# Reordering of prefetches, PSUM bank use and tail work across the mixer, routing and expert phases

A Trainium2 kernel in raw Bass, reviewed for correctness before it was run.

## The reference

~~~python
import math
import jax, jax.numpy as jnp
from jax import lax
import numpy as np
D_MODEL = 1024
BATCH = 1
SEQ = 256
DEPTH = 4
N_MIXERS = 3
N_A = (DEPTH + 2) // 3
N_B = (DEPTH + 1) // 3
N_C = DEPTH // 3
CONV_WIDTH = 3
RET_HEADS = 4
RET_DK = D_MODEL // RET_HEADS
RET_DV = 2 * RET_DK
RET_VDIM = RET_HEADS * RET_DV
RET_CHUNK = 128
ROPE_BASE = 10000.0
SGU_HALF = 3 * D_MODEL
SGU_GROUPS = 4
SGU_GD = SGU_HALF // SGU_GROUPS
SGU_CHUNK = 128
N_EXPERTS = 16
N_GROUPS = 4
EXPERTS_PER_GROUP = N_EXPERTS // N_GROUPS
TOP_K = 2
D_EXPERT = D_MODEL // 2
PLE_DIM = 256
ALPHA = (2 * DEPTH) ** 0.25
BETA = (8 * DEPTH) ** -0.25
LN_EPS = 1e-5
kernel_name = "hybrid_conv_retention_sgu_moe_deepnorm"
def _layer_norm(x, g, b):
    xf = x.astype(jnp.float32)
    mu = jnp.mean(xf, axis=-1, keepdims=True)
    xc = xf - mu
    var = jnp.mean(xc * xc, axis=-1, keepdims=True)
    return (xc * lax.rsqrt(var + LN_EPS) * g + b).astype(x.dtype)
def _short_conv_mixer(x, w_in, conv_w, w_out):
    bch = x @ w_in
    b_gate, c_gate, h = jnp.split(bch, 3, axis=-1)
    z = c_gate * h
    zc = lax.conv_general_dilated(
        z, conv_w[:, None, :].astype(z.dtype),
        window_strides=(1,), padding=[(CONV_WIDTH - 1, 0)],
        dimension_numbers=("NWC", "WIO", "NWC"),
        feature_group_count=D_MODEL)
    return (b_gate * zc) @ w_out
def _rotary(t, cos, sin):
    t1, t2 = jnp.split(t, 2, axis=-1)
    return jnp.concatenate([t1 * cos - t2 * sin, t2 * cos + t1 * sin], axis=-1)
def _retention_mixer(x, w_in, w_out):
    bsz, seq, _ = x.shape
    n_chunks = seq // RET_CHUNK
    proj = x @ w_in
    q, k, v, g = jnp.split(proj, [D_MODEL, 2 * D_MODEL, 2 * D_MODEL + RET_VDIM], axis=-1)
    q = q.astype(jnp.float32).reshape(bsz, seq, RET_HEADS, RET_DK)
    k = k.astype(jnp.float32).reshape(bsz, seq, RET_HEADS, RET_DK) * (RET_DK ** -0.5)
    v = v.astype(jnp.float32).reshape(bsz, seq, RET_HEADS, RET_DV)
    pos = jnp.arange(seq, dtype=jnp.float32)
    inv_freq = 1.0 / (ROPE_BASE ** jnp.linspace(0.0, 1.0, RET_DK // 2, dtype=jnp.float32))
    ang = pos[:, None] * inv_freq[None, :]
    cos = jnp.cos(ang)[:, None, :]
    sin = jnp.sin(ang)[:, None, :]
    q = _rotary(q, cos, sin)
    k = _rotary(k, cos, sin)
    def to_chunks(t):
        return t.reshape(bsz, n_chunks, RET_CHUNK, RET_HEADS, -1).transpose(1, 0, 3, 2, 4)
    qc, kc, vc = to_chunks(q), to_chunks(k), to_chunks(v)
    log_gamma = jnp.log(1.0 - 2.0 ** (-5.0 - jnp.arange(RET_HEADS, dtype=jnp.float32)))
    idx = jnp.arange(RET_CHUNK, dtype=jnp.float32)
    diff = idx[:, None] - idx[None, :]
    decay_mask = jnp.where(diff >= 0,
                           jnp.exp(log_gamma[:, None, None] * jnp.maximum(diff, 0.0)), 0.0)
    q_decay = jnp.exp(log_gamma[:, None] * (idx[None, :] + 1.0))
    k_decay = jnp.exp(log_gamma[:, None] * (RET_CHUNK - 1.0 - idx[None, :]))
    chunk_decay = jnp.exp(log_gamma * RET_CHUNK)
    scores = jnp.einsum("nbhcd,nbhsd->nbhcs", qc, kc) * decay_mask[None, None]
    inner = jnp.einsum("nbhcs,nbhse->nbhce", scores, vc)
    def step(state, inp):
        q_i, k_i, v_i = inp
        cross = jnp.einsum("bhcd,bhde->bhce", q_i, state) * q_decay[None, :, :, None]
        state = state * chunk_decay[None, :, None, None] + jnp.einsum(
            "bhcd,bhce->bhde", k_i * k_decay[None, :, :, None], v_i)
        return state, cross
    state0 = jnp.zeros((bsz, RET_HEADS, RET_DK, RET_DV), jnp.float32)
    _, cross = lax.scan(step, state0, (qc, kc, vc))
    o = (inner + cross).transpose(1, 0, 3, 2, 4).reshape(bsz, seq, RET_HEADS, RET_DV)
    mu = jnp.mean(o, axis=-1, keepdims=True)
    oc = o - mu
    o = oc * lax.rsqrt(jnp.mean(oc * oc, axis=-1, keepdims=True) + LN_EPS)
    o = o.reshape(bsz, seq, RET_VDIM).astype(x.dtype)
    return (jax.nn.silu(g) * o) @ w_out
def _sgu_mixer(x, w_in, ln_g, ln_b, w_s, b_s, w_out):
    bsz, seq, _ = x.shape
    n_chunks = seq // SGU_CHUNK
    z = jax.nn.gelu(x @ w_in, approximate=False)
    u, v = jnp.split(z, 2, axis=-1)
    v = _layer_norm(v, ln_g, ln_b).reshape(bsz, n_chunks, SGU_CHUNK, SGU_GROUPS, SGU_GD)
    causal = jnp.tril(jnp.ones((SGU_CHUNK, SGU_CHUNK), w_s.dtype))
    ws = w_s * causal[None]
    vs = jnp.einsum("gts,bnsgd->bntgd", ws, v) + b_s.T[None, None, :, :, None]
    return (u * vs.reshape(bsz, seq, SGU_HALF)) @ w_out
def _moe(h, router_w, router_b, w_gate, w_up, w_down):
    bsz, seq, d = h.shape
    hf = h.reshape(bsz * seq, d)
    scores = jax.nn.sigmoid((hf @ router_w).astype(jnp.float32))
    sel = scores + router_b.astype(jnp.float32)
    grp = lax.top_k(sel.reshape(-1, N_GROUPS, EXPERTS_PER_GROUP), 2)[0].sum(-1)
    g_idx = jnp.argmax(grp, axis=-1)
    in_group = (jnp.arange(N_EXPERTS) // EXPERTS_PER_GROUP)[None, :] == g_idx[:, None]
    _, e_idx = lax.top_k(jnp.where(in_group, sel, -jnp.inf), TOP_K)
    w = jnp.take_along_axis(scores, e_idx, axis=-1)
    w = w / jnp.sum(w, axis=-1, keepdims=True)
    combine = jnp.sum(jax.nn.one_hot(e_idx, N_EXPERTS, dtype=jnp.float32) * w[..., None],
                      axis=1).astype(h.dtype)
    y = jnp.zeros_like(hf)
    for e in range(N_EXPERTS):
        he = jax.nn.silu(hf @ w_gate[e]) * (hf @ w_up[e])
        y = y + combine[:, e:e + 1] * (he @ w_down[e])
    return y.reshape(bsz, seq, d)
def setup_inputs(seed: int = 0) -> dict:
    key = jax.random.key(seed)
    ks = jax.random.split(key, 24)
    def nrm(k, shape, scale):
        return jax.random.normal(k, shape, jnp.float32) * scale
    return {
        "x": nrm(ks[0], (BATCH, SEQ, D_MODEL), 1.0),
        "p": nrm(ks[1], (DEPTH, BATCH, SEQ, PLE_DIM), 1.0),
        "a_w_in": nrm(ks[2], (N_A, D_MODEL, 3 * D_MODEL), D_MODEL ** -0.5),
        "a_conv_w": nrm(ks[3], (N_A, CONV_WIDTH, D_MODEL), CONV_WIDTH ** -0.5),
        "a_w_out": nrm(ks[4], (N_A, D_MODEL, D_MODEL), D_MODEL ** -0.5 * BETA),
        "b_w_in": nrm(ks[5], (N_B, D_MODEL, 2 * D_MODEL + 2 * RET_VDIM), D_MODEL ** -0.5),
        "b_w_out": nrm(ks[6], (N_B, RET_VDIM, D_MODEL), RET_VDIM ** -0.5 * BETA),
        "c_w_in": nrm(ks[7], (N_C, D_MODEL, 2 * SGU_HALF), D_MODEL ** -0.5),
        "c_ln_g": 1.0 + nrm(ks[8], (N_C, SGU_HALF), 0.02),
        "c_ln_b": nrm(ks[9], (N_C, SGU_HALF), 0.02),
        "c_w_s": nrm(ks[10], (N_C, SGU_GROUPS, SGU_CHUNK, SGU_CHUNK), 0.5 * SGU_CHUNK ** -0.5),
        "c_b_s": 1.0 + nrm(ks[11], (N_C, SGU_GROUPS, SGU_CHUNK), 0.1),
        "c_w_out": nrm(ks[12], (N_C, SGU_HALF, D_MODEL), SGU_HALF ** -0.5 * BETA),
        "router_w": nrm(ks[13], (D_MODEL, N_EXPERTS), D_MODEL ** -0.5),
        "router_b": nrm(ks[14], (N_EXPERTS,), 0.01),
        "moe_w_gate": nrm(ks[15], (DEPTH, N_EXPERTS, D_MODEL, D_EXPERT), D_MODEL ** -0.5),
        "moe_w_up": nrm(ks[16], (DEPTH, N_EXPERTS, D_MODEL, D_EXPERT), D_MODEL ** -0.5),
        "moe_w_down": nrm(ks[17], (DEPTH, N_EXPERTS, D_EXPERT, D_MODEL), D_EXPERT ** -0.5 * BETA),
        "ln_g": 1.0 + nrm(ks[18], (DEPTH, 2, D_MODEL), 0.02),
        "ln_b": nrm(ks[19], (DEPTH, 2, D_MODEL), 0.02),
        "ple_w_proj": nrm(ks[20], (DEPTH, PLE_DIM, D_MODEL), PLE_DIM ** -0.5),
        "ple_w_gate": nrm(ks[21], (DEPTH, D_MODEL, D_MODEL), D_MODEL ** -0.5),
        "ple_b_gate": nrm(ks[22], (DEPTH, D_MODEL), 0.02),
    }
def reference(x, p, a_w_in, a_conv_w, a_w_out, b_w_in, b_w_out, c_w_in, c_ln_g, c_ln_b,
              c_w_s, c_b_s, c_w_out, router_w, router_b, moe_w_gate, moe_w_up, moe_w_down,
              ln_g, ln_b, ple_w_proj, ple_w_gate, ple_b_gate):
    for i in range(DEPTH):
        mixer, slot = i % N_MIXERS, i // N_MIXERS
        if mixer == 0:
            mix = _short_conv_mixer(x, a_w_in[slot], a_conv_w[slot], a_w_out[slot])
        elif mixer == 1:
            mix = _retention_mixer(x, b_w_in[slot], b_w_out[slot])
        else:
            mix = _sgu_mixer(x, c_w_in[slot], c_ln_g[slot], c_ln_b[slot],
                             c_w_s[slot], c_b_s[slot], c_w_out[slot])
        x = _layer_norm(ALPHA * x + mix, ln_g[i, 0], ln_b[i, 0])
        ffn = _moe(x, router_w, router_b, moe_w_gate[i], moe_w_up[i], moe_w_down[i])
        x = _layer_norm(ALPHA * x + ffn, ln_g[i, 1], ln_b[i, 1])
        emb = p[i] @ ple_w_proj[i]
        gate = jax.nn.sigmoid(x @ ple_w_gate[i] + ple_b_gate[i])
        x = x + gate * emb
    return x
_drawn_inputs = setup_inputs
def setup_inputs(seed=0):
    import zlib
    import numpy as np
    out = dict(_drawn_inputs(seed))
    spreads = {}
    factors = {'c_ln_g': 26.394, 'c_ln_b': 22.346, 'ple_b_gate': 3.499}
    for name, (base, spread) in spreads.items():
        noise = np.random.default_rng([zlib.crc32(name.encode()), seed]).standard_normal(out[name].shape)
        drawn = base * np.exp(spread * noise) if base else spread * noise
        out[name] = __import__('jax').numpy.asarray(drawn.astype(out[name].dtype))
    for name, factor in factors.items():
        out[name] = (out[name] * factor).astype(out[name].dtype)
    return out
~~~

## The kernel before

This version passed the check below.

Parts that the change does not touch are left out, as marked.

~~~python
import numpy as np
import concourse.bass as bass
from concourse import mybir
from contextlib import ExitStack
P = 128
D = 1024
SEQ = 256
T = SEQ // P
DEPTH = 4
KD = D // P
NB = 512
HEADS, DK, DV = 4, 256, 512
VD = HEADS * DV
SGU, SGROUPS = 3 * D, 4
SGD = SGU // SGROUPS
SVB = SGD // 2
NE, NG = 16, 4
FE = D // 2
PLE = 256
ALPHA = float((2 * DEPTH) ** 0.25)
LN_EPS = 1e-5
RING = 6
HIGH = 4
SLOT = 4 * NB
HALF = 64
PAIRS = NE // 2
PAIR_SLOTS = 12
EXPERT_SLOTS = PAIRS * PAIR_SLOTS
ROUNDS = SEQ // HALF - 1
MIXER_SLOTS = {0: (2 * 3 * D // NB, 4), 1: (2 * (2 * D + 2 * VD) // NB, 2 * VD // NB),
# ... lines 31 to 49 left out
RAW_OF, HIGH_OF = dense_places()
# ... lines 51 to 68 left out
STREAM = expert_stream()
AT = {job: k for k, job in enumerate(STREAM)}
ROW = {"gate": 0, "up": 4, "down": 8}
EARLY_K, LATE_K, LAST_K = 3, 9, 10
WHOLE = 2
QUICK = 4
LATER = range(3, 7)
BEHIND = [{8: 1, 9: 1, 10: 1, 11: 1, 12: 1, 13: 1, **more} for more in ({14: 2, 15: 3}, {27: 3, 31: 1}, {27: 2, 31: 2, 35: 1})]
# ... lines 77 to 150 left out
def build(nc, A, out):
    F = mybir.dt.float32
    FR = mybir.dt.float32r
    I32 = mybir.dt.int32
    ALU = mybir.AluOpType
    ACT = mybir.ActivationFunctionType
    X = mybir.AxisListType.X
    starts = slot_starts()
    ctx = ExitStack()
    with ctx:
        def sb(name, *shape, dt=F):
            return ctx.enter_context(nc.sbuf_tensor(name, [P, *shape], dt))
        def sem(name):
            return ctx.enter_context(nc.semaphore(name))
        WORK = 18432
        RAW, HI = WORK, WORK + RING * SLOT
        EMB = HI + HIGH * SLOT
        XT = EMB + T * D
        NORM = XT + 2 * KD * SEQ
        BIAS = NORM + 2 * D
        ARENA = BIAS + SLOT
# ... lines 172 to 223 left out
        psum = ctx.enter_context(nc.psum_tensor("psum", [P, 8, NB], F))
# ... lines 225 to 247 left out
        EX = 6 * SLOT
# ... lines 249 to 332 left out
        OVER = {"tensor": ["xg0", "xg1", "gate", "up", "place", "turn", "down", "put"],
# ... lines 334 to 357 left out
        def wait_block(eng, L, b, t, tile0):
            if t == 0:
                eng.wait_ge(tile0, b + 1)
            else:
                eng.wait_ge(weights_used, starts[L][0] + 2 * (b + 1))
        def wait_rows(eng, L, t, tile0, count, end):
            if t == 0:
                eng.wait_ge(tile0, count)
            else:
                eng.wait_ge(weights_used, end)
        def group_jobs(q):
            if q:
# ... lines 370 to 378 left out
        def _(sp):
            def load(n):
# ... lines 381 to 384 left out
                elif m is not None:
                    sp.wait_ge(weights_used, m + 1)
                sp.dma_start(raw[:, at, :], A["slots"][n]).then_inc(slot_full[at], 16)
            def load_x(t):
                sp.dma_start(x[:, t, :], A["x"][0, t * P:(t + 1) * P, :]).then_inc(s_x[t], 16)
            def wait_place(L, k):
# ... lines 391 to 395 left out
                elif kind == "raw":
                    sp.wait_ge(weights_used, max(m for m in range(n + 1) if RAW_OF[m] == i) + 1)
                elif kind == "high":
                    sp.wait_ge(weights_used, max(m for m in range(n) if HIGH_OF[m] == i) + 1)
                elif kind == "bias":
                    sp.wait_ge(x_tile_ready, 6 * L)
                elif kind == "spare":
                    if L:
                        sp.wait_ge(experts_used, last_use(L - 1, ("spare", i)))
                elif kind == "norm":
                    sp.wait_ge(x_tile_ready, 6 * L + 2)
                elif kind == "x":
                    sp.wait_ge(x_lo_ready, T * (L + 1))
                elif kind == "xg":
                    sp.wait_ge(weights_used, starts[L][0] + MIXER_SLOTS[L % 3][0])
                elif kind == "y":
                    sp.wait_ge(weights_used, n)
                elif kind == "emb":
                    sp.wait_ge(weights_used, n + 1)
                elif L % 3 == 0 and i < 3:
                    sp.wait_ge(mt_in_psum[L], (4, 4, 8)[i])
# ... lines 417 to 422 left out
                elif L % 3 == 1 and i == 1:
                    sp.wait_ge(weights_used, n)
                else:
                    sp.wait_ge(weights_used, starts[L][0] + 28)
            def load_expert(L, k):
                p, part, i = STREAM[k]
# ... lines 429 to 478 left out
        def _(pool):
            nc.gpsimd.memset(ones[:, :], 1.0).then_inc(s_ones, 1)
            pool.wait_ge(slot_full[RAW_OF[1]], 16)
            pool.dma_start(p_in, A["p"][0, 0].rearrange("(t p) d -> p t d", p=P)).then_inc(p_loaded, 16)
            rows = [0]
            def spread(tile, ready, count):
                nc.gpsimd.partition_broadcast(tile, tile[0:1]).then_inc(ready, count)
            def load_norm(L, i):
                for a, name in enumerate(("ln_g", "ln_b")):
                    pool.dma_start(ln_par[0:1, a, :], A[name][L, i].unsqueeze(0)).then_inc(norm_row, 16)
                rows[0] += 32
                pool.wait_ge(norm_row, rows[0])
                spread(ln_par[:, :, :].rearrange("p a n -> p (a n)"), lnp_loaded, 32)
            pool.wait_ge(weights_used, 4)
            load_norm(0, 0)
            for L in range(DEPTH):
                if L % 3 == 2:
                    pool.wait_ge(x_tile_ready, 6 * L - 1)
                    pool.dma_start(sgu_w, A["c_w_s"][0].rearrange("g t s -> t g s")).then_inc(sw_loaded, 16)
                if L:
                    pool.wait_ge(x_tile_ready, 6 * L)
                    pool.dma_start(p_in, A["p"][L, 0].rearrange("(t p) d -> p t d", p=P)).then_inc(p_loaded, 16)
                if L % 3 == 1:
                    pool.dma_start(rot, A["rotary"]).then_inc(b_loaded, 16)
                    pool.dma_start(decay, A["decay"]).then_inc(b_loaded, 16)
                if L % 3 == 2:
                    for a, name in enumerate(("c_ln_g", "c_ln_b")):
                        pool.dma_start(c_ln[0:1, a, :], A[name][0].unsqueeze(0)).then_inc(gate_norm_row, 16)
                    pool.wait_ge(gate_norm_row, 32)
                    spread(c_ln[:, :, :].rearrange("p a n -> p (a n)"), c_loaded, 32)
                pool.wait_ge(experts_used, last_use(L, ("norm", 0)))
                load_norm(L, 1)
                pool.wait_ge(experts_used, last_use(L, ("bias", 0)))
                pool.dma_start(bgate[0:1, :], A["ple_b_gate"][L].unsqueeze(0)).then_inc(bias_row, 16)
                pool.wait_ge(bias_row, 16 * (L + 1))
                spread(bgate[:, :], bg_loaded, 16)
                if L + 1 < DEPTH:
                    pool.wait_ge(x_tile_ready, 6 * L + 4)
                    load_norm(L + 1, 0)
        @block.tensor
        def _(pe):
            mm = nc.tensor.matmul
            def quarters(n):
                return (w_hi[:, HIGH_OF[n], :].rearrange("p (j n) -> p j n", j=4),
                        w_lo[:, RAW_OF[n], :].rearrange("p (j n) -> p j n", j=4))
            def slot(n):
                pe.wait_ge(lo_ready, split_count(n))
                return quarters(n)
            def product(out, lhs, rhs, start, stop):
                mm(out, lhs[0], rhs[0], start=start, stop=False)
                mm(out, lhs[0], rhs[1], start=False, stop=False)
                return mm(out, lhs[1], rhs[0], start=False, stop=stop)
            def part(v, *at):
                return [a[at] for a in v]
            ALL = slice(None)
            def transpose4(bank, chunks):
                for i, c in enumerate(chunks):
                    last = nc.tensor.transpose(psum[:, bank, i * P:(i + 1) * P], c, ident[:, :])
                return last
            def keep_running(n, bank):
                for _ in range(n):
                    mm(psum[:, bank, :], constant[:, 0:P], constant[:, P:P + NB], start=True, stop=True)
            def transpose_tile(k, t):
                for q in range(2):
                    if k == 0:
                        pe.wait_ge(s_x[t], 16)
                    else:
                        pe.wait_ge((x_half_ready, x_tile_ready)[q], 2 * (k - 1) + t + 1)
                    transpose4(4 + 2 * t + q, [x[:, t, (4 * q + i) * P:(4 * q + i + 1) * P] for i in range(4)]
                               ).then_inc(xt_in_psum, 1)
# ... lines 549 to 565 left out
            def project_slot(L, q, t, i):
# ... lines 567 to 573 left out
                for j in range(4):
                    if n < QUICK and t == 0:
                        pe.wait_ge(quarter_lo, 4 * n + j + 1)
                    last = product(psum[:, 2 * t + c, :], part(xT, ALL, 4 * half + j, bass.ts(t, P)),
                                   part(w, ALL, j), half == 0 and j == 0, half == 1 and j == 3)
                if t == 1:
                    last.then_inc(weights_used, 1)
                elif half == 1:
                    last.then_inc(proj_in_psum[L], 1)
            def project_half(L, q, c):
                for i in range(2 * c, 2 * c + 2):
                    for t in range(T):
                        project_slot(L, q, t, i)
            def first_group(L):
                turned_tile(3 * L, 0)
                for i in range(4):
                    if i == 3:
                        transpose_tile(3 * L, 1)
                        if L % 3 == 2:
                            pe.wait_ge(sw_masked, 1)
                            transpose4(3, [sgu_w[:, g, :] for g in range(SGROUPS)]).then_inc(sw_in_psum, 1)
                    project_slot(L, 0, 0, i)
                turned_tile(3 * L, 1)
                if L % 3 == 2:
                    pe.wait_ge(sw_ready, 1)
                for i in range(4):
                    if i == 2:
                        pe.wait_ge(pt_ready, L + 1)
                    project_slot(L, 0, 1, i)
                    if i == 0:
                        turn_p(L)
            def rows_slot(n, count, lhs, q, t, i, done):
                s = 4 * q + i
                w = slot(n + s)
                order = [(j, c) for j in range(2) for c in range(2)]
                if s == count - 1:
                    order = [(j, c) for c in range(2) for j in range(2)]
                for j, c in order:
                    last = product(psum[:, 2 * t + c, :], part(lhs, ALL, 2 * s + j, t),
                                   part(w, ALL, 2 * j + c), s == 0 and j == 0, s == count - 1 and j == 1)
                    if s == count - 1 and (j, c) == (1, 0) and done is not emb_in_psum:
                        last.then_inc(half_done, 1)
                if t == 1:
                    last.then_inc(weights_used, 1)
                elif s == count - 1:
                    last.then_inc(done, 1)
            xv = [a[:, :, :] for a in xT]
            def tiled(v):
                return [a.rearrange("p j (t n) -> p j t n", t=T) for a in v]
            def rows_both(n, count, lhs, s):
# ... lines 624 to 630 left out
            def gate_slot(L, t, i):
# ... lines 632 to 652 left out
                if t:
                    last.then_inc(weights_used, 1)
                elif i == 3:
                    last.then_inc(ple_done, 1)
# ... lines 657 to 759 left out
            def sgu_mixer(L):
                n = starts[L][0] + 24
                def spatial(m):
                    for k in range(4 * m, 4 * m + 4):
# ... lines 764 to 771 left out
                        mm(tiles(psum[:, 4 + k % 4, 0:SVB]), sgu_wT[:, b // 2, :], sv[:, c, 3 * b:3 * b + 3, :],
                           start=True, stop=True).then_inc(vs_in_psum, 1)
                def turn(m):
                    pe.wait_ge(uv_ready, (8, 12, 16)[m])
# ... lines 776 to 805 left out
            def route(L):
# ... lines 807 to 815 left out
                def embed(t, i):
# ... lines 817 to 819 left out
                    if i == 3:
                        last.then_inc(*((weights_used, 1) if t else (emb_in_psum, 1)))
                pe.wait_ge(s_const, 16)
                pe.wait_ge(slot_full[RAW_OF[n_emb]], raw_arrivals(n_emb))
# ... lines 824 to 862 left out
            def turn_hidden():
                return transpose4(5, [hid[:, i * P:(i + 1) * P] for i in range(4)])
            def put_back(where, what, t, c, start, stop, bank0=0):
                for i in range(2):
                    last = mm(psum[:, bank0 + 2 * t + c, :], where[:, t * P:(t + 1) * P], what[i][:, c * NB:(c + 1) * NB],
                              start=start and i == 0, stop=stop and i == 1)
                return last
            def experts(L):
                def take(*job):
                    k = AT[job]
                    pe.wait_ge(expert_full[places[L][k]], expert_arrivals(L, k))
                    return quarters_of(expert_slot(L, k))
                def wide(p, part, bank, s):
                    w = take(p, part, s)
                    at = p % 2 * P
# ... lines 878 to 884 left out
                def turn(p):
                    pe.wait_ge(h_ready, PAIRS * L + p + 1)
                    turn_hidden().then_inc(ht_in_psum, 1)
                def put(p):
                    pe.wait_ge(place_ready, PAIRS * L + p + 1)
                    pe.wait_ge(y_ready, 2 * (PAIRS * L + p + 1))
                    for t in range(1 if p in LATER else T):
                        for c in range(2):
# ... lines 893 to 895 left out
                def add_x(t):
                    for c in range(2):
                        for part_of_x in x_split:
                            mm(psum[:, 2 * t + c, :], ident_r[:, :], part_of_x[:, t, c * NB:(c + 1) * NB],
                               start=False, stop=False)
                def put_later(p):
                    for c in range(2):
                        put_back(place_of(p), outputs(L, p), 1, c, False, False)
# ... lines 904 to 912 left out
                def turn_pick(p):
# ... lines 914 to 916 left out
                    last.then_inc(place_in_psum, 1)
                pe.wait_ge(pick_ready, 2 * T * L + T)
                pe.wait_ge(x_lo_ready, T * (L + 1))
                for i in range(2):
# ... lines 921 to 927 left out
                crowded = pe.value_load(flag[0:1, 0:1], min_val=0, max_val=NE)
                pe.wait_ge(pick_ready, 2 * T * (L + 1))
                for s in range(4):
                    if s == 2:
# ... lines 932 to 934 left out
                for p in range(1, PAIRS):
# ... lines 936 to 952 left out
                    wide(p, "up", 5, 1)
                    if last_pair:
                        wide(p, "up", 5, 2)
                    if p // 2 + 1 < NG:
                        pe.wait_ge(xg_ready, gathered(p, 1))
                    else:
                        pe.wait_ge(place_ready, PAIRS * L + p + 1)
                    down(p - 1, 0, 6)
                    if not last_pair:
                        wide(p, "up", 5, 2)
                        pe.wait_ge(y_ready, 2 * (PAIRS * L + p) - 1)
                        down(p - 1, 1, 6)
                    wide(p, "up", 5, 3)
                pe.wait_ge(y_ready, 2 * (PAIRS * (L + 1) - 1) - 1)
                down(PAIRS - 2, 1, 6)
                turn(PAIRS - 1)
                pe.wait_ge(ident_ready, 1)
                add_x(0)
                put(PAIRS - 2)
                pe.wait_ge(ht_ready, PAIRS * (L + 1))
                down(PAIRS - 1, 0, 4)
                pe.wait_ge(place_ready, PAIRS * (L + 1))
                down(PAIRS - 1, 1, 7)
                pe.wait_ge(y_ready, 2 * PAIRS * (L + 1) - 1)
                put_back(place_of(PAIRS - 1), y, 0, 0, False, True).then_inc(put_half, 1)
                put_later(LATER[1])
                pe.wait_ge(y_ready, 2 * PAIRS * (L + 1))
                put_back(place_of(PAIRS - 1), y, 0, 1, False, True).then_inc(ffn_done, 1)
                add_x(1)
                for p in (LATER[0], *LATER[2:]):
                    put_later(p)
                for c in range(2):
                    last = put_back(place_of(PAIRS - 1), y, 1, c, False, True)
                last.then_inc(ffn_done, 1)
                with pe.If(crowded > 0):
                    o = over[L]
                    with pe.Fori(0, ROUNDS) as r:
                        with pe.Fori(0, PAIRS) as p:
                            pe.wait_ge(o["pick"], 2 * T + (T + 1) * r + (T + 1))
                            wait_over(pe, L, "vector", "weighed", r, p)
                            for q in range(2):
                                for j in range(4):
                                    for t in range(T):
                                        c = (4 * q + j) * P
                                        for a in range(2):
                                            last = mm(psum[:, 4 + q, j * P:(j + 1) * P], x_split[a][:, t, c:c + P],
                                                      pick[:, t, bass.ts(p, P)], start=t + a == 0, stop=t + a == T)
                                last.then_inc(o["tensor"], 1)
# ... lines 1001 to 1019 left out
                            wait_over(pe, L, "vector", "place", r, p)
                            wait_over(pe, L, "vector", "y1", r, p)
                            for t in range(T):
                                for c in range(2):
                                    last = put_back(place_over, y_over, t, c, True, True, 4)
                            last.then_inc(o["tensor"], 1)
            pe.wait_ge(s_ones, 1)
            keep_warm(16)
            pe.wait_ge(s_ident, 16)
            transpose_tile(0, 0)
            keep_warm(20)
            for L in range(DEPTH):
                (conv_mixer, retention_mixer, sgu_mixer)[L % 3](L)
                if L == 0:
                    pe.wait_ge(s_const, 16)
                route(L)
                experts(L)
                pe.wait_ge(general_done, L + 1)
                keep_running(3, 5)
                transpose_tile(3 * L + 2, 0)
                keep_running(3, 1)
                for i in range(4):
                    if i == 2:
                        transpose_tile(3 * L + 2, 1)
                    gate_slot(L, 0, i)
                for i in range(4):
                    if i == 3 and L + 1 < DEPTH:
                        transpose_tile(3 * L + 3, 0)
                    gate_slot(L, 1, i)
        @block.scalar
        def _(act):
            split, stop = [0], [starts[0][2]]
            def copy(dst, src, func=ACT.Copy):
                return nc.scalar.activation(dst, src, func)
            def quad(bank):
                return psum[:, bank, :].rearrange("p (j n) -> p j n", j=4)
            def split_slot(n):
                act.wait_ge(slot_full[RAW_OF[n]], raw_arrivals(n))
                for L in range(DEPTH):
                    if starts[L][2] <= n < starts[L][2] + HIGH:
                        act.wait_ge(experts_used, last_use(L, ("high", HIGH_OF[n])))
                        act.wait_ge(ffn_done, T * (L + 1))
                if split_after(n) > 0:
                    act.wait_ge(weights_used, split_after(n))
                if n < QUICK:
                    for j in range(4):
                        cols = slice(j * NB, (j + 1) * NB)
                        copy(w_hi[:, HIGH_OF[n], cols], raw[:, RAW_OF[n], cols]).then_inc(quarter_hi, 1)
                else:
                    copy(w_hi[:, HIGH_OF[n], :], raw[:, RAW_OF[n], :]).then_inc(hi_ready, 1)
            def split_behind(used):
                while split[0] < stop[0] and split_after(split[0]) <= used:
                    if split[0] not in whole_slots:
                        split_slot(split[0])
                    split[0] += 1
            def save_tile(k, t):
                for q in range(2):
                    act.wait_ge(xt_in_psum, 4 * k + 2 * t + q + 1)
                    turned_x = x_whole if q < whole_quads(k, t) else xT[0]
                    copy(turned_x[:, 4 * q:4 * q + 4, t * P:(t + 1) * P], quad(4 + 2 * t + q)).then_inc(xt_hi, 1)
            def save_group(L, q, save):
                n = starts[L][0] + 4 * q
                split_behind(n)
                for b, t in group_jobs(q):
                    if q and t == 0:
                        split_behind(n + 2 * (b % 2) + 1)
                    if (q, b, t) == (0, 0, 1):
                        act.wait_ge(pt_in_psum, L + 1)
                        copy(pT, psum[:, 3, :].rearrange("p (j n) -> p j n", j=2)).then_inc(pt_ready, 1)
                    wait_block(act, L, b, t, proj_in_psum[L])
                    save(b, t, psum[:, 2 * t + b % 2, :]).then_inc(proj_ready[L], 1)
                    if t:
                        split_behind(n + 2 * (b % 2 + 1))
            def first_group(L, save):
                n = starts[L][0]
                split_behind(n)
                save_tile(3 * L, 1)
                if L % 3 == 2:
                    act.wait_ge(sw_in_psum, 1)
                    copy(sgu_wT, quad(3)).then_inc(sw_ready, 1)
                save_group(L, 0, save)
            def conv_mixer(L):
                n = starts[L][0]
                def save(b, t, bank):
                    return copy(ch[:, t, b * NB:(b + 1) * NB] if b < 4 else b_in[:, t, (b - 4) * NB:(b - 3) * NB], bank)
                first_group(L, save)
                save_group(L, 1, save)
                split_behind(n + 9)
                for k in range(4):
                    act.wait_ge(mt_in_psum[L], k + 1)
                    t, q = divmod(k, 2)
                    copy(zT[:, 4 * q:4 * q + 4, 2 + t * P:2 + (t + 1) * P], quad(4 + k)).then_inc(mt_ready[L], 1)
                act.wait_ge(mt_ready[L], 4)
                act.wait_ge(pad_ready[L], 1)
                if L == 0:
                    act.wait_ge(s_const, 16)
                if L == 0:
                    act.wait_ge(s_ident, 16)
                    copy(ident_r[:, :], ident).then_inc(ident_ready, 1)
                for j in range(KD):
                    nc.scalar.activation(conv[:, j, :], zT[:, j, 0:SEQ], ACT.Copy,
                                         scale=conv_w[:, L // 3, 0, j:j + 1]).then_inc(tap_ready[L], 1)
                def save_gT(q):
                    for t in range(T):
                        act.wait_ge(conv_ready[L], 2 * q + t + 1)
                        at = (slice(None), slice(4 * q, 4 * q + 4), bass.ts(t, P))
                        copy(gT[0][at], bT[at]).then_inc(conv_hi[L], 1)
                for b, t in group_jobs(2):
                    wait_block(act, L, b, t, proj_in_psum[L])
# ... lines 1129 to 1135 left out
            def retention_mixer(L):
# ... lines 1137 to 1150 left out
                def save_oT(first):
                    for k in range(first, first + 4):
                        h, c = divmod(k, 2)
                        act.wait_ge(oT_in_psum, k + 1)
                        copy(oT[0][:, 4 * h:4 * h + 4, c * P:(c + 1) * P], quad(4 + k % 4)).then_inc(oT_hi, 1)
                n = starts[L][0]
                first_group(L, save)
# ... lines 1158 to 1181 left out
            def sgu_mixer(L):
# ... lines 1183 to 1185 left out
                def save_uvT(m):
                    for k in range(4 * m, 4 * m + 4):
                        s, t = divmod(k, 2)
                        act.wait_ge(mt_in_psum[L], k + 1)
                        copy(uvT[0][:, 4 * s:4 * s + 4, t, :], quad(4 + k % 4)).then_inc(uv_hi, 1)
                n = starts[L][0]
                first_group(L, save)
# ... lines 1193 to 1208 left out
            def split_x(L, t):
                act.wait_ge(weights_used, starts[L][1])
                act.wait_ge(x_tile_ready, 6 * L + t + 1)
                copy(x_split[0][:, t, :], x[:, t, :]).then_inc(x_hi_ready, 1)
            def save_embedding(L, t):
                wait_rows(act, L, t, emb_in_psum, L + 1, starts[L][2])
                for c in range(2):
                    copy(emb[:, t, c * NB:(c + 1) * NB], psum[:, 2 * t + c, :]).then_inc(emb_ready, 1)
            def route(L):
                act.wait_ge(logits_done, L + 1)
                copy(score[:, :, :], psum[:, 4, 0:T * NE].rearrange("p (t e) -> p t e", t=T), ACT.Sigmoid
                     ).then_inc(score_ready, 1)
            def experts(L):
                n_gate = starts[L][2]
                def save_gather(Q, i, bank):
                    act.wait_ge(xg_in_psum, 16 * L + 4 * Q + i + 1)
                    copy(xg[:, Q % 2, 2 * i:2 * i + 2, :], quads(bank, 2)).then_inc(xg_ready, 1)
                def save_hT(p):
                    act.wait_ge(ht_in_psum, PAIRS * L + p + 1)
                    copy(hT[:, :, :], quad(5)).then_inc(ht_ready, 1)
                def save_y(p, c, bank):
                    act.wait_ge(experts_used, expert_done(L, p, "down", 2 * c + 1))
                    copy(outputs(L, p)[0][:, c * NB:(c + 1) * NB], psum[:, bank, :]).then_inc(y_hi, 1)
                for i in range(4):
                    save_gather(0, i, (5, 6, 7, 5)[i])
                def sigmoid(p):
                    act.wait_ge(experts_used, expert_done(L, p, "gate", 3))
                    copy(hid, psum[:, 4, :], ACT.Sigmoid).then_inc(sig_ready, 1)
                for p in range(PAIRS - 1):
                    if p:
# ... lines 1239 to 1260 left out
                with act.If(crowded > 0):
                    o = over[L]
                    for r in range(ROUNDS):
                        i = PAIRS * r
                        with act.Fori(0, PAIRS) as p:
                            for q in range(2):
                                wait_over(act, L, "tensor", f"xg{q}", r, p)
                                copy(xg_over[:, 4 * q:4 * q + 4, :], quad(4 + q)).then_inc(o["scalar"], 1)
                            wait_over(act, L, "tensor", "gate", r, p)
                            copy(hid, psum[:, 6, :], ACT.Sigmoid).then_inc(o["scalar"], 1)
# ... lines 1271 to 1304 left out
        def _(dve):
# ... lines 1306 to 1449 left out
            def retention_mixer(L):
# ... lines 1451 to 1469 left out
                def save_rest(k):
                    h, c = divmod(k, 2)
                    dve.wait_ge(oT_hi, k + 1)
                    at = (slice(None), slice(4 * h, 4 * h + 4), bass.ts(c, P))
                    rest(oT[1][at], quad(4 + k % 4), oT[0][at]).then_inc(oT_ready, 1)
                def normalize(first):
                    jobs = range(first, first + 4)
# ... lines 1477 to 1517 left out
            def sgu_mixer(L):
                n = starts[L][0]
                dve.wait_ge(sw_loaded, 16)
                tt(sgu_w, sgu_w, causal[:, :].unsqueeze(1).broadcast_to([P, SGROUPS, P]), ALU.mult
                   ).then_inc(sw_masked, 1)
                first_group(L)
                for q in range(3):
# ... lines 1525 to 1549 left out
                def save_uvT(m):
                    for k in range(4 * m, 4 * m + 4):
                        s, t = divmod(k, 2)
                        dve.wait_ge(uv_hi, k + 1)
                        at = (slice(None), slice(4 * s, 4 * s + 4), t)
                        rest(uvT[1][at], quad(4 + k % 4), uvT[0][at]).then_inc(mt_ready[L], 1)
                dve.wait_ge(v_ready, 12)
                dve.wait_ge(proj_ready[L], 20)
# ... lines 1558 to 1575 left out
            def route(L):
                TG = T * NG
# ... lines 1578 to 1600 left out
                compare(gscore[:, :, :], T, cmp2)
                after(steps[0] - 1)
                break_ties(T, cmp2)
                step(nc.vector.tensor_reduce(cnt[:, :], cmp1[:, :, :, :], X, ALU.add))
                after(steps[0] - 1)
                step(nc.vector.tensor_reduce(gcnt[:, :, :], cmp2[:, :, :, :], X, ALU.add))
                after(steps[0] - 1)
                step(ts(best[:, :, :], cnt[:, :, :], 1.5, None, ALU.is_lt))
                after(steps[0])
                stt(chosen[:, :, :].rearrange("p t (g e) -> p (t g) e", g=NG),
                    gcnt[:, :, :].rearrange("p t g -> p (t g)").unsqueeze(2).broadcast_to([P, TG, 4]), 0.5, best[:, :, :],
                    ALU.is_lt, ALU.mult).then_inc(chosen_ready, 1)
                dve.wait_ge(chosen_ready, L + 1)
                step(tt(cw[:, :, :], score[:, :, :], chosen[:, :, :], ALU.mult))
                split_x(L, 1)
                dve.wait_ge(rank_in_psum, 2 * L + 1)
                link(stt(key[:, :, :], psum[:, 5, 0:T * NE].rearrange("p (t e) -> p t e", t=T), 1.0,
                         chosen[:, :, :], ALU.add, ALU.mult))
                dve.wait_ge(rank_in_psum, 2 * (L + 1))
                step(ts(big[:, :], psum[:, 4, 0:NE], HALF + 0.5, None, ALU.is_gt))
                for part in (slice(0, 4), slice(4, NE)):
                    for t in range(T):
                        choose(t, part).then_inc(pick_ready, 1)
                link(nc.vector.tensor_reduce(den[:, :], cw[:, :, :], X, ALU.add))
                link(nc.vector.tensor_reduce(bigmax[:, :], big[:, :], X, ALU.max))
                nc.vector.tensor_copy(flag[:, :], bigmax[:, :]).then_inc(flag_ready, 1)
                link(nc.vector.reciprocal(den[:, :], den[:, :]))
                link(stt(comb[:, :, :], cw[:, :, :], 1 / ALPHA, den[:, :].unsqueeze(2).broadcast_to([P, T, NE]),
                         ALU.mult, ALU.mult))
                split_behind(starts[L][1] - 1)
            def choose(t, part):
                n = part.stop - part.start
                return tt(pick[:, t, part.start * HALF:part.stop * HALF].rearrange("p (e s) -> p e s", e=n),
                          slot_no.unsqueeze(1).broadcast_to([P, n, HALF]),
                          key[:, t, part].unsqueeze(2).broadcast_to([P, n, HALF]), ALU.is_equal)
            def weigh(of_pair, weight):
                return tt(pw[:, :, :].rearrange("p t (e s) -> p t e s", e=2),
                          of_pair.bitcast(F).rearrange("p t (e s) -> p t e s", e=2),
                          weight.unsqueeze(3).broadcast_to([P, T, 2, HALF]), ALU.mult)
            def experts(L):
                n_gate = starts[L][2]
                def save_y(p, c, bank):
                    dve.wait_ge(y_hi, 2 * (PAIRS * L + p) + c + 1)
                    cols = slice(c * NB, (c + 1) * NB)
                    high, low = outputs(L, p)
                    rest(low[:, cols], psum[:, bank, :], high[:, cols]).then_inc(y_ready, 1)
                def weigh_pair(p):
                    if p:
                        dve.wait_ge(place_in_psum, PAIRS * L + p)
                    else:
                        dve.wait_ge(pick_ready, 2 * T * (L + 1))
                    weigh(pick[:, :, p * P:(p + 1) * P], comb[:, :, 2 * p:2 * p + 2]).then_inc(pw_ready, 1)
                def silu(p):
                    dve.wait_ge(sig_ready, PAIRS * L + p + 1)
                    tt(hid, hid, psum[:, 4, :], ALU.mult).then_inc(silu_ready, 1)
                def save_place(p):
# ... lines 1657 to 1660 left out
                    elif p > 5:
                        dve.wait_ge(put_done, 3 * (L + 1))
                    ts(place_of(p), psum[:, 6, 0:SEQ], 0.0, None, ALU.is_gt).then_inc(place_ready, 1)
                def hidden(p):
                    dve.wait_ge(silu_ready, PAIRS * L + p + 1)
# ... lines 1666 to 1685 left out
                save_y(PAIRS - 1, 1, 7)
                dve.wait_ge(put_half, L + 1)
                row_stats(0, 0)
                dve.wait_ge(flag_ready, L + 1)
                crowded = dve.value_load(flag[0:1, 0:1], min_val=0, max_val=NE)
                with dve.If(crowded > 0):
                    o = over[L]
                    dve.wait_ge(ffn_done, T * (L + 1))
                    rows = [(x[:, t, c * NB:(c + 1) * NB], psum[:, 2 * t + c, :]) for t in range(T) for c in range(2)]
                    for of_x, bank in rows:
                        nc.vector.tensor_copy(of_x, bank).then_inc(o["pick"], 1)
                    dve.wait_ge(o["pick"], 2 * T)
                    for r in range(ROUNDS):
# ... lines 1699 to 1703 left out
                        for t in range(T):
                            choose(t, slice(0, NE)).then_inc(o["pick"], 1)
                        dve.wait_ge(o["pick"], 2 * T + (T + 1) * (r + 1))
                        with dve.Fori(0, PAIRS) as p:
# ... lines 1708 to 1718 left out
                            for c in range(2):
                                cols = slice(c * NB, (c + 1) * NB)
                                wait_over(dve, L, "scalar", f"y{c}", r, p)
                                rest(y_over[1][:, cols], psum[:, 6 + c, :], y_over[0][:, cols]).then_inc(o["vector"], 1)
                            wait_over(dve, L, "tensor", "put", r, p)
                            for t in range(T):
                                for c in range(2):
# ... lines 1726 to 1735 left out
            for L in range(DEPTH):
# ... lines 1737 to 1753 left out
                dve.sem_inc(general_done, 1)
                dve.wait_ge(ffn_done, T * L + 1)
                row_stats(0, 1)
                layer_norm(0, 2 * L + 1)
                dve.wait_ge(ffn_done, T * L + 2)
                for c in range(2):
                    row_stats(1, c)
# ... lines 1761 to 1787 left out
def kernel(**inputs):
# ... lines 1789 to 1793 left out
    for name, a in arrays.items():
        feed[f"in_{name}"] = a
        aps[name] = nc.dram_tensor(f"in_{name}", a.shape, mybir.dt.from_np(a.dtype), kind="ExternalInput").ap()
    out = nc.dram_tensor("out", (1, SEQ, D), mybir.dt.float32, kind="ExternalOutput").ap()
# ... lines 1798 to 1801 left out
~~~

## The change

The change shortens several stalls between engines. Small parameter loads are issued at other points, and the spatial-weight transpose moves to bank 4 behind the first right-tile projection. Routing publishes the first four experts' one-hot columns before the overflow test, so gathering can start sooner. At the end of the expert phase the pair 6 and pair 7 put-backs are merged per column half, the other deferred put-backs follow, and some warm-up matmuls are dropped.

~~~diff
--- before.py
+++ after.py
@@ -495,9 +495,9 @@
                 if L % 3 == 2:
                     pool.wait_ge(x_tile_ready, 6 * L - 1)
                     pool.dma_start(sgu_w, A["c_w_s"][0].rearrange("g t s -> t g s")).then_inc(sw_loaded, 16)
                 if L:
-                    pool.wait_ge(x_tile_ready, 6 * L)
+                    pool.wait_ge(x_half_ready, 6 * L)
                     pool.dma_start(p_in, A["p"][L, 0].rearrange("(t p) d -> p t d", p=P)).then_inc(p_loaded, 16)
                 if L % 3 == 1:
                     pool.dma_start(rot, A["rotary"]).then_inc(b_loaded, 16)
                     pool.dma_start(decay, A["decay"]).then_inc(b_loaded, 16)
@@ -505,17 +505,17 @@
                     for a, name in enumerate(("c_ln_g", "c_ln_b")):
                         pool.dma_start(c_ln[0:1, a, :], A[name][0].unsqueeze(0)).then_inc(gate_norm_row, 16)
                     pool.wait_ge(gate_norm_row, 32)
                     spread(c_ln[:, :, :].rearrange("p a n -> p (a n)"), c_loaded, 32)
+                if L:
+                    pool.wait_ge(weights_used, starts[L][0] + 6)
+                    load_norm(L, 0)
                 pool.wait_ge(experts_used, last_use(L, ("norm", 0)))
                 load_norm(L, 1)
                 pool.wait_ge(experts_used, last_use(L, ("bias", 0)))
                 pool.dma_start(bgate[0:1, :], A["ple_b_gate"][L].unsqueeze(0)).then_inc(bias_row, 16)
                 pool.wait_ge(bias_row, 16 * (L + 1))
                 spread(bgate[:, :], bg_loaded, 16)
-                if L + 1 < DEPTH:
-                    pool.wait_ge(x_tile_ready, 6 * L + 4)
-                    load_norm(L + 1, 0)
         @block.tensor
         def _(pe):
             mm = nc.tensor.matmul
             def quarters(n):
@@ -588,21 +588,21 @@
                 turned_tile(3 * L, 0)
                 for i in range(4):
                     if i == 3:
                         transpose_tile(3 * L, 1)
-                        if L % 3 == 2:
-                            pe.wait_ge(sw_masked, 1)
-                            transpose4(3, [sgu_w[:, g, :] for g in range(SGROUPS)]).then_inc(sw_in_psum, 1)
                     project_slot(L, 0, 0, i)
                 turned_tile(3 * L, 1)
-                if L % 3 == 2:
-                    pe.wait_ge(sw_ready, 1)
                 for i in range(4):
                     if i == 2:
                         pe.wait_ge(pt_ready, L + 1)
+                        if L % 3 == 2:
+                            pe.wait_ge(sw_ready, 1)
                     project_slot(L, 0, 1, i)
                     if i == 0:
                         turn_p(L)
+                        if L % 3 == 2:
+                            pe.wait_ge(sw_masked, 1)
+                            transpose4(4, [sgu_w[:, g, :] for g in range(SGROUPS)]).then_inc(sw_in_psum, 1)
             def rows_slot(n, count, lhs, q, t, i, done):
                 s = 4 * q + i
                 w = slot(n + s)
                 order = [(j, c) for j in range(2) for c in range(2)]
@@ -967,20 +967,18 @@
                 down(PAIRS - 2, 1, 6)
                 turn(PAIRS - 1)
                 pe.wait_ge(ident_ready, 1)
                 add_x(0)
-                put(PAIRS - 2)
                 pe.wait_ge(ht_ready, PAIRS * (L + 1))
                 down(PAIRS - 1, 0, 4)
                 pe.wait_ge(place_ready, PAIRS * (L + 1))
                 down(PAIRS - 1, 1, 7)
-                pe.wait_ge(y_ready, 2 * PAIRS * (L + 1) - 1)
-                put_back(place_of(PAIRS - 1), y, 0, 0, False, True).then_inc(put_half, 1)
-                put_later(LATER[1])
-                pe.wait_ge(y_ready, 2 * PAIRS * (L + 1))
-                put_back(place_of(PAIRS - 1), y, 0, 1, False, True).then_inc(ffn_done, 1)
+                for c in range(2):
+                    put_back(place_of(PAIRS - 2), outputs(L, PAIRS - 2), 0, c, False, False)
+                    pe.wait_ge(y_ready, 2 * PAIRS * (L + 1) - 1 + c)
+                    put_back(place_of(PAIRS - 1), y, 0, c, False, True).then_inc((put_half, ffn_done)[c], 1)
                 add_x(1)
-                for p in (LATER[0], *LATER[2:]):
+                for p in LATER:
                     put_later(p)
                 for c in range(2):
                     last = put_back(place_of(PAIRS - 1), y, 1, c, False, True)
                 last.then_inc(ffn_done, 1)
@@ -1034,11 +1032,10 @@
                     pe.wait_ge(s_const, 16)
                 route(L)
                 experts(L)
                 pe.wait_ge(general_done, L + 1)
-                keep_running(3, 5)
                 transpose_tile(3 * L + 2, 0)
-                keep_running(3, 1)
+                keep_running(1, 1)
                 for i in range(4):
                     if i == 2:
                         transpose_tile(3 * L + 2, 1)
                     gate_slot(L, 0, i)
@@ -1085,19 +1082,19 @@
                         split_behind(n + 2 * (b % 2) + 1)
                     if (q, b, t) == (0, 0, 1):
                         act.wait_ge(pt_in_psum, L + 1)
                         copy(pT, psum[:, 3, :].rearrange("p (j n) -> p j n", j=2)).then_inc(pt_ready, 1)
+                        if L % 3 == 2:
+                            act.wait_ge(sw_in_psum, 1)
+                            copy(sgu_wT, quad(4)).then_inc(sw_ready, 1)
                     wait_block(act, L, b, t, proj_in_psum[L])
                     save(b, t, psum[:, 2 * t + b % 2, :]).then_inc(proj_ready[L], 1)
                     if t:
                         split_behind(n + 2 * (b % 2 + 1))
             def first_group(L, save):
                 n = starts[L][0]
                 split_behind(n)
                 save_tile(3 * L, 1)
-                if L % 3 == 2:
-                    act.wait_ge(sw_in_psum, 1)
-                    copy(sgu_wT, quad(3)).then_inc(sw_ready, 1)
                 save_group(L, 0, save)
             def conv_mixer(L):
                 n = starts[L][0]
                 def save(b, t, bank):
@@ -1615,13 +1612,14 @@
                 split_x(L, 1)
                 dve.wait_ge(rank_in_psum, 2 * L + 1)
                 link(stt(key[:, :, :], psum[:, 5, 0:T * NE].rearrange("p (t e) -> p t e", t=T), 1.0,
                          chosen[:, :, :], ALU.add, ALU.mult))
+                for t in range(T):
+                    choose(t, slice(0, 4)).then_inc(pick_ready, 1)
                 dve.wait_ge(rank_in_psum, 2 * (L + 1))
                 step(ts(big[:, :], psum[:, 4, 0:NE], HALF + 0.5, None, ALU.is_gt))
-                for part in (slice(0, 4), slice(4, NE)):
-                    for t in range(T):
-                        choose(t, part).then_inc(pick_ready, 1)
+                for t in range(T):
+                    choose(t, slice(4, NE)).then_inc(pick_ready, 1)
                 link(nc.vector.tensor_reduce(den[:, :], cw[:, :, :], X, ALU.add))
                 link(nc.vector.tensor_reduce(bigmax[:, :], big[:, :], X, ALU.max))
                 nc.vector.tensor_copy(flag[:, :], bigmax[:, :]).then_inc(flag_ready, 1)
                 link(nc.vector.reciprocal(den[:, :], den[:, :]))
~~~

## The check

The check is the build for the chip, then a run in the instruction-level simulator with its race detector on. The run must end, and the outputs must be finite and agree with the reference within bounds. The ways it can end:

A. it passes
B. a data race: two accesses to the same memory (SBUF, PSUM or DRAM) that nothing orders, a PSUM bank conflict among them
C. a semaphore race: a wait that different increments can meet, or an increment or clear that is not ordered with a wait and can change what the wait sees
D. deadlock or hang: instructions wait on each other for ever, whether the build finds the cycle, the simulator stops, or the run times out
E. NaN or inf turns up in an output or on the way
F. wrong values: finite, but they differ from the reference by more than the check allows
G. a read of memory that was never written or still holds another tile's data, or an access out of bounds
H. the build refuses the kernel: no space, an operand or instruction that the hardware rules do not allow, or a check of the builder such as low-precision accumulation
I. the chip stops the program with an error

## The review, before the run

**Routing order and bank 4 (highest risk).** Two PSUM banks feed the end of `route` on the vector engine. `key` reads bank 5 and `big` reads `psum[:, 4, 0:NE]`.

Before the change, `big` was issued ahead of every `choose`. The tensor engine's first wait in `experts`, `pe.wait_ge(pick_ready, 2 * T * L + T)`, therefore also proved that the bank 4 read had finished.

Now the two `choose(t, slice(0, 4))` come first, then the `rank_in_psum` wait, then `big`. With L=0, `pick_ready` reaches 2 before `big` is issued. The later increments to 3 and 4, or `flag_ready`, cover the read.

So the question is what the tensor engine writes between `pick_ready` 4L+2 and the first wait that covers `big`.
- The scalar engine drains the first gathers from banks 5, 6, 7, 5, which are harmless here. `key` is complete through `link`.
- Pair 0's gate product goes to bank 4, because `sigmoid` and `silu` both read `psum[:, 4, :]`.
- That product needs only `xg_ready` and the expert weights. Group 0 uses exactly the first four experts' picks.
- The section before `crowded = pe.value_load(...)` has seven unseen lines. The loop after the full `pick_ready` wait has three, which must hold pair 0's up product and work needing the full pick. The gate product therefore most likely sits before both the flag wait and the full wait.

In that layout nothing orders the vector read of bank 4 with the tensor write. `x_lo_ready`, `xg_ready` and `expert_full` all descend from events before `big`. In practice the read would usually win by time, but a race detector needs a semaphore. The Trainium skill's PSUM page also says that two engines on one bank and quadrant are not arbitrated. This place deserves the least trust.

**`key` to `choose`.** `link` must increment and then wait, since `flag` reads `bigmax` directly after a `link`. The hoisted `choose` is safe. `pick_ready` still gains 2T per layer.

**Tail of the experts.**
- Dropping `put(PAIRS - 2)` drops a wait for `y_ready` 16L+14.
- Column half 0 of pair 6 is covered by the earlier wait for 16L+13.
- Half 1 is read only after the wait for 16L+15.
- `place_ready` 8L+8 covers pair 6's place.
- Pair 6's outputs already had to survive until `put_later`.
- Bank 0 ends with `put_half` and bank 1 with `ffn_done`, one increment each as before.
- All four `LATER` pairs still reach banks 2 and 3.
- `put_done` is waited at 3 per layer, which fits pairs 0 to 2 only, so losing `put(6)` should cost no count.

**SGU transpose in bank 4.** The earlier users of bank 4 are the reads of x tile 0, closed by `turned_tile(3 * L, 0)`. The scalar engine copies after `sw_in_psum`, and the tensor engine waits `sw_ready` at i == 2. The scalar order (pT, then quad(4), then block 0 of tile 1) matches the tensor order, so there is no cycle. Bank 3 is still protected by `pt_ready`.

**Norm parameters.** The `load_norm` call order is unchanged, so the `norm_row` and `lnp_loaded` counts hold. `weights_used` at `starts[L][0] + 6` follows the wait on `x_tile_ready` 6L, so the old parameters have been consumed. All pool loads that the first six slots need are issued before that wait, so there is no deadlock.

**`x_half_ready` in the pool.** The count 6L is right: three stages of two tiles per layer. The wait is weaker, because the last half of tile 1 may still be running while `p_in`, `rot`, `decay` and `c_ln` are loaded. If one of them overlaps the part of a buffer that this last half of the gated-embedding step still uses, that is a second race. The layout is not shown.

**Warm-up matmuls.** Fewer writes to banks 5 and 1 only remove accesses.

**Numerics.** Only the order of fp32 accumulation changes. No new operand shapes or dtypes appear.

Chances: A 27%, B 63%, C 2%, D 3%, E 0.5%, F 2%, G 1.5%, H 0.5%, I 0.5%.

Forecast: B.

## The result

The version failed with a data race.

~~~text
PsumBankConflict: PSUM bank conflict (core 0): PE WRITE(psum) and the earlier DVE READ(psum) both use PSUM bank 4, partitions 0-31, and nothing orders them: the earlier instruction is DVE instruction #114 and engine PE is only synchronized with DVE instructions through #113. Two engines may not access one 2048-byte PSUM bank within the same 32-partition quadrant at the same time, reads included and whether or not their bytes overlap (here partitions 0-127 on DVE and 0-63 on PE): the bank is one single-ported RAM per partition and the hardware does not arbitrate. On trn2 the NEFF runs to completion and NRT reports TRAINIUM_NC_ERROR_TYPE_PSUM_COLLISION (NRT_EXEC_COMPLETED_WITH_ERR, code 1004), a colliding read can return corrupted data and a colliding Activation or DVE write is mostly dropped; measured for every pairing of a PE write, an Activation read or write and a DVE read or write in one block, clean across quadrants and across banks. Order the two with a semaphore wait, or put them on different banks. (neuron-cc's scheduler fences such pairs, in a pass concourse does not run; Tile serializes the accesses to each PSUM bank.)
Prior Instruction I-11447 : DVE TensorScalarPtr wait:S[rank_in_psum]>=2 out=[dt.float32@big_set:[[16, 128], [1, 16]]] in=[dt.float32@psum_set+2048:[[4096, 128], [1, 16]], 64.5] op0=AluOpType.is_gt reverse0=False op1=AluOpType.bypass reverse1=False apply_transpose=False is_tensor_scalar_addr=False is_scalar_tensor_tensor=False is_tensor_tensor_scan=False negate_second_output=False  update:S[dve_step]++1
Current Instruction I-2373 :  PE Matmult wait:S[expert_full_bias0]>=16 out=[dt.float32@psum_set+2048:[[4096, 64], [1, 512]]] in=[dt.float32@expert_bias_58_set:[[2048, 128], [1, 512]], dt.float32@xg_63_set:[[4096, 128], [1, 64]]] start_tensor_calc=True stop_tensor_calc=False tile_size=(128, 64) tile_position=(0, 0) 
Prior Instruction Traceback:
  File
~~~

## The repair

A later version passed the same check. Against the failing version:

~~~diff
--- before.py
+++ after.py
@@ -1607,22 +1607,22 @@
                 stt(chosen[:, :, :].rearrange("p t (g e) -> p (t g) e", g=NG),
                     gcnt[:, :, :].rearrange("p t g -> p (t g)").unsqueeze(2).broadcast_to([P, TG, 4]), 0.5, best[:, :, :],
                     ALU.is_lt, ALU.mult).then_inc(chosen_ready, 1)
                 dve.wait_ge(chosen_ready, L + 1)
                 step(tt(cw[:, :, :], score[:, :, :], chosen[:, :, :], ALU.mult))
                 split_x(L, 1)
                 dve.wait_ge(rank_in_psum, 2 * L + 1)
                 link(stt(key[:, :, :], psum[:, 5, 0:T * NE].rearrange("p (t e) -> p t e", t=T), 1.0,
                          chosen[:, :, :], ALU.add, ALU.mult))
-                for t in range(T):
-                    choose(t, slice(0, 4)).then_inc(pick_ready, 1)
+                choose(0, slice(0, 4)).then_inc(pick_ready, 1)
                 dve.wait_ge(rank_in_psum, 2 * (L + 1))
                 step(ts(big[:, :], psum[:, 4, 0:NE], HALF + 0.5, None, ALU.is_gt))
+                choose(1, slice(0, 4)).then_inc(pick_ready, 1)
                 for t in range(T):
                     choose(t, slice(4, NE)).then_inc(pick_ready, 1)
                 link(nc.vector.tensor_reduce(den[:, :], cw[:, :, :], X, ALU.add))
                 link(nc.vector.tensor_reduce(bigmax[:, :], big[:, :], X, ALU.max))
                 nc.vector.tensor_copy(flag[:, :], bigmax[:, :]).then_inc(flag_ready, 1)
                 link(nc.vector.reciprocal(den[:, :], den[:, :]))
                 link(stt(comb[:, :, :], cw[:, :, :], 1 / ALPHA, den[:, :].unsqueeze(2).broadcast_to([P, T, NE]),
                          ALU.mult, ALU.mult))
                 split_behind(starts[L][1] - 1)
~~~

## Why

**The fault.** The failing version moved the first `choose` calls of `route` on the vector engine ahead of the read of bank 4:

- `choose(t, slice(0, 4)).then_inc(pick_ready, 1)` for t = 0 and 1
- `dve.wait_ge(rank_in_psum, 2 * (L + 1))`
- `step(ts(big[:, :], psum[:, 4, 0:NE], HALF + 0.5, None, ALU.is_gt))`

The tensor engine opens `experts` with `pe.wait_ge(pick_ready, 2 * T * L + T)`. In the version before, `big` stood ahead of every `choose`, so meeting this wait also proved that `big` had been issued earlier on the vector engine's in-order queue and was complete. After the move, the count is reached by the two `choose` calls alone, and the wait says nothing about `big`.

**How the message comes about.** The prior instruction waits for `rank_in_psum` >= 2. Since the code waits for `2 * (L + 1)`, this is L = 0. There `pick_ready` needs 2, which the two hoisted calls supply.

The message prints the `rank_in_psum` wait as part of the `big` instruction, DVE #114. The instruction just before it in code order is `choose(1, slice(0, 4))`. This fits "only synchronized with DVE instructions through #113"; the numbering itself is not printed further.

The tensor engine then writes at `psum_set+2048`. With `NB` = 512 columns per bank, that is bank 4. The write covers 64 partitions (`HALF`), has `start_tensor_calc=True`, takes `xg` as stationary operand and waits on `expert_full_bias0`. This matches pair 0's first gate product, whose result `copy(hid, psum[:, 4, :], ACT.Sigmoid)` reads later.

Its weight wait comes from a load. Its `xg` data comes from scalar-engine copies that follow the tensor engine's own gathers. Neither adds knowledge of a later vector instruction. The checker therefore finds a vector read and a tensor write in one bank and quadrant with no order between them.

**The repair.** It keeps `choose(0, slice(0, 4))` early and moves one line behind `big`:

`choose(1, slice(0, 4)).then_inc(pick_ready, 1)`

The second increment of the layer now belongs to an instruction behind `big` on the same in-order queue. The existing wait for `2 * T * L + T` covers the read again. No new semaphore or wait is needed, and `pick_ready` still gains 2T = 4 per layer.

This is a cure rather than a silencing, because it restores the ordering path of the passing version. The price is that the first gather again waits until the second rank result has arrived and `big` has run. Only the t = 0 picks keep the head start.

**What had no part in it.** The repair touches only this place. The SGU transpose into bank 4, the moved `load_norm`, the `x_half_ready` wait, the regrouped put-backs and the shorter warm-up all remain in the later version, which passed.

**What is not settled.** The lines between the gathers and the first gate product are left out, so its identity rests on the bank, the shape and the operands in the message. The report concerns L = 0. The same code serves every layer, but nothing printed shows the later layers of the failing version. An alternative that keeps both `choose` calls early and adds a tensor-engine wait for `big` before the first write of bank 4 is not run.

## On a chip

It could do harm: the Trainium skill's PSUM page states that a tensor-engine write meeting a vector-engine read in one bank and quadrant is not arbitrated, ends with error 1004 and can give the reader wrong data, here the counts that decide `flag`. By the code, the tensor engine must first gather and wait for the scalar engine's copies while `big` reads only 16 columns, so an overlap in time looks unlikely. Nothing shown measures it on a chip.

## The review in hindsight

The review named the cause and chose the right letter. The deciding step was to ask what the first `pick_ready` wait used to prove besides the picks: "the tensor engine's first wait in `experts` ... therefore also proved that the bank 4 read had finished". It then counted that `pick_ready` reaches 2 before `big` for L = 0, and looked for the next tensor write of bank 4 through its readers `sigmoid` and `silu`.

It could not see the lines that place the gate product and said so with "most likely"; the message fits that placement: it shows a tensor write of bank 4 that is ordered only behind DVE #113. It also closed the other paths correctly by noting that `x_lo_ready`, `xg_ready` and `expert_full` give no order against `big`.

The weaker suspicion about `x_half_ready` ("that is a second race" if buffers overlap) was left open as conditional. The later version keeps that line and passed, so the check found no race there.

## What to carry to other kernels

When a signalling instruction is moved earlier on an in-order queue, list everything that used to stand before it. The consumer's wait may have been the only order for an unrelated read as well. For each PSUM access that now falls behind the signal, find the next access to that bank by another engine, reads included, and name the semaphore wait that orders the two. Disjoint columns do not help, since the Trainium skill's PSUM page counts any two engines on one bank and quadrant at the same time as a collision.
